# A change to a kernel

A Trainium2 kernel in Tile. Each change is traced through the code before it is run; then its result is given, and at the end why.

## The inputs

From the reference program:

~~~python
D_MODEL = 1024
BATCH = 1
SEQ = 256
DEPTH = 1
CHUNK = 64
Q_BLOCK = 128
EPS = 1e-6
MLSTM_HEADS = 4
MLSTM_HD = D_MODEL // MLSTM_HEADS
MLSTM_W = MLSTM_HEADS * MLSTM_HD
CONV_K = 4
DIFF_HEADS = 8
DIFF_HD = D_MODEL // (2 * DIFF_HEADS)
DIFF_W = DIFF_HEADS * 2 * DIFF_HD
RET_HEADS = 4
RET_HD = D_MODEL // RET_HEADS
RET_W = RET_HEADS * RET_HD
FFN_HIDDEN = -(-8 * D_MODEL // (3 * 256)) * 256
IN_SIZES = (MLSTM_W, MLSTM_W, MLSTM_W, MLSTM_W, MLSTM_HEADS, MLSTM_HEADS,
            DIFF_W, DIFF_W, DIFF_W,
            RET_W, RET_W, RET_W, RET_W,
            3 * D_MODEL)
N_IN = sum(IN_SIZES)
DEPTH_2 = 2
GRID_W = 64
CTX_LEN = 256
N_MIXERS = 2
N_A = (DEPTH_2 + 1) // 2
N_B = DEPTH_2 // 2
D_MIX = D_MODEL
CHUNK_2 = 128
CM_GROUPS = 8
CM_GROUP_DIM = D_MIX // CM_GROUPS
SSM_GROUP = 16
SSM_GROUPS = D_MIX // SSM_GROUP
SSM_STATE = 64
PEER_HEADS = 8
PEER_KEYS = 128
PEER_EXPERTS = PEER_KEYS * PEER_KEYS
PEER_TOPK = 16
PEER_DKEY = 512
PEER_DHALF = PEER_DKEY // 2
def setup_inputs(seed=0):
    out = dict(first_inputs(seed))
    for name, value in second_inputs(seed + 1).items():
        if name != "x":
            out[name + "_2"] = value
    return out
def setup_inputs(seed=0):
    import zlib
    import numpy as np
    out = dict(_drawn_inputs(seed))
    spreads = {}
    factors = {'ctx_2': 64.0,
     'c_ctx_2': 64.0,
     'ada_b_2': 4.336,
     'norm1_g_2': 8.0,
     'norm2_g_2': 8.0,
     'final_g_2': 7.388,
     'cm_ln_g_2': 8.0,
     'cm_ln_b_2': 8.0,
     'cm_b_s_2': 8.0,
     'ssm_lam_re_2': 64.0,
     'ssm_lam_im_2': 44.328,
     'ssm_log_step_2': 56.384,
     'ssm_b_re_2': 64.0,
     'ssm_b_im_2': 64.0,
     'ssm_c_re_2': 64.0,
     'ssm_c_im_2': 64.0,
     'peer_w_q_2': 5.151,
     'peer_keys_2': 5.132,
     'peer_u_2': 5.716,
     'peer_v_2': 5.097}
    for name, (base, spread) in spreads.items():
        noise = np.random.default_rng([zlib.crc32(name.encode()), seed]).standard_normal(out[name].shape)
        drawn = base * np.exp(spread * noise) if base else spread * noise
        out[name] = __import__('jax').numpy.asarray(drawn.astype(out[name].dtype))
    for name, factor in factors.items():
        out[name] = (out[name] * factor).astype(out[name].dtype)
    return out
~~~

## The kernel

This version passes the check below. Parts that the changes do not touch are left out, as marked.

~~~python
import math
from contextlib import ExitStack
import numpy as np
import concourse.bass as bass
import concourse.tile as tile
from concourse import bacc, mybir
from concourse._compat import with_exitstack
from concourse.bass_utils import run_bass_kernel_spmd
F32 = mybir.dt.float32
F32R = mybir.dt.float32r
I32 = mybir.dt.int32
U32 = mybir.dt.uint32
# ... lines 13 to 15 left out
P = 128
S = 256
D = 1024
KD = 8
NT = 2
EPS = 1e-6
BIG = 3.0e38
FH = 22
# ... lines 24 to 29 stand in the diff
    def __init__(self, c, src, n, size=4096):
        self.per = n // 2
        self.tiles = []
        self.n = 2048 // self.per
        for h in range(2):
# ... lines 35 to 37 left out
            t = c.wp.tile([P, 2048], F32, tag="w", name="w")
            c.nc.sync.dma_start(t[:, : hi - lo], src[:, lo:hi])
# ... lines 40 to 50 left out
        self.I = I
# ... lines 52 to 54 left out
        self.lo_pool = 0.0
    def clone(self, **pools):
        c = Ctx(self.tc, self.I, {})
        c.__dict__.update(self.__dict__)
        c.__dict__.update(pools)
        return c
    def low(self):
        return self.tc.high_priority(-LOW)
    def ps(self, pool=None):
        return (pool or self.psum).tile([P, 512], F32, tag="b", name="psb")
    def w(self, src, n, size=4096):
        return Weights(self, src, n, size)
    def half(self):
        return self.tmp.tile([P, 512], F32, tag="half", name="half")
    def setup(self):
        nc, I, pers = self.nc, self.I, self.pers
# ... lines 71 to 74 left out
        self.ident = load("ident", [P, P])
        self.adab = load("ada_b_t", [P, 2, 48])
        self.ng = load("norm_g_t", [P, 2, 2, KD])
        cv = load("cvec", [P, KD, 2])
        self.sc = pers.tile([P, KD, 2], F32, name="sc")
# ... lines 80 to 82 left out
    def evac(self, out, in_, scale=None, bias=None, eng=None):
        nc = self.nc
        if eng is None:
            self.flip ^= 1
            eng = "a" if self.flip else "v"
        if eng == "a":
            if scale is None and bias is None:
                nc.scalar.copy(out, in_)
            elif bias is None:
                nc.scalar.mul(out, in_, scale)
            else:
                nc.scalar.activation(out, in_, AF.Identity, bias=bias, scale=1.0 if scale is None else scale)
        else:
            if scale is None and bias is None:
                nc.vector.tensor_copy(out, in_)
            elif bias is None:
                nc.vector.tensor_scalar(out, in_, scale, None, ALU.mult)
            elif scale is None:
                nc.vector.tensor_scalar(out, in_, bias, None, ALU.add)
            else:
                nc.vector.tensor_scalar(out, in_, scale, bias, ALU.mult, ALU.add)
# ... lines 104 to 119 left out
    def transpose_tok(self, src, dst, scale=None, bias=None, eng=None):
# ... lines 121 to 148 left out
    def norm_feat(self, src, scale, bias, put, perm=False):
        nc = self.nc
        r = self.rstd(self.sumsq([[src[:, t, cc * 512 : (cc + 1) * 512] for cc in range(2)] for t in range(NT)]), D, NT)
        for t in range(NT):
            for cc in range(2):
                xh = self.rows_scaled(src, r, t, cc)
                ps = self.ps()
                for b in range(4):
                    nc.tensor.transpose(ps[:, b * P : (b + 1) * P], xh[:, b * P : (b + 1) * P], self.ident)
                full = self.half().rearrange("p (b s) -> p b s", b=4)
                for b in range(4):
                    k = 4 * cc + b
                    o, i = full[:, b, :], ps[:, b * P : (b + 1) * P]
                    if perm:
                        o = o.rearrange("p (a j) -> p a j", a=4)
                        i = i.rearrange("p (j a) -> p a j", a=4)
                    self.evac(o, i, scale=scale[:, k : k + 1], bias=None if bias is None else bias[:, k : k + 1])
                put(t, cc, full)
    def norm_h3(self, pool, src, scale, bias=None, perm=False):
        hh, hl = (pool.tile([P, KD, S], F32R, tag=f"hs{j}", name=f"hs{j}") for j in range(2))
        def put(t, cc, full):
            o = (slice(None), slice(4 * cc, 4 * cc + 4), slice(t * P, (t + 1) * P))
            self.nc.scalar.copy(hh[o], full)
            self.nc.vector.tensor_tensor(hl[o], full, hh[o].bitcast(F32), ALU.subtract)
        self.norm_feat(src, scale, bias, put, perm)
        return hh, hl
    def transpose_h3(self, pool, src, tags, scale=None):
# ... lines 176 to 194 left out
    def split(self, src, pool=None, tag="sp", n=1024, bufs=SPLB):
# ... lines 196 to 201 left out
        eng = nc.vector
# ... lines 203 to 207 left out
    def mm_tok(self, ps, w, hT, t):
        for k in range(KD):
            self.nc.tensor.matmul(ps, hT[:, k, t * P : (t + 1) * P], w[k], start=k == 0, stop=k == KD - 1)
    def mm3_tok(self, w, h3, pool=None):
        hh, hl = h3
        mm = self.nc.tensor.matmul
        outs = [self.ps(pool) for _ in range(NT)]
# ... lines 215 to 238 left out
def first_block(c, x):
    nc, I = c.nc, c.I
    tc = c.tc
    with ExitStack() as ctx:
        b1 = ctx.enter_context(tc.tile_pool(name="b1", bufs=1))
        g = b1.tile([P, 4, KD], F32, name="gains")
        nc.scalar.dma_start(g, I["norm_gains_t"])
        h3 = c.norm_h3(b1, x, g[:, 0, :])
# ... lines 247 to 285 left out
        with tc.tile_pool(name="ml", bufs=1) as ml:
# ... lines 287 to 320 left out
            gt = ml.tile([P, NT, 2, 4], F32, name="gt")
# ... lines 322 to 344 left out
            den = ml.tile([P, NT, 4], F32, name="den")
# ... lines 346 to 391 left out
        with tc.tile_pool(name="rt", bufs=1) as rt:
# ... lines 393 to 433 left out
        with ExitStack() as dctx:
# ... lines 435 to 441 left out
            with tc.tile_pool(name="lm", bufs=1) as lm:
                lmb = lm.tile([P, 4, 64], F32, name="lmb")
                nc.scalar.dma_start(lmb, I["diff_lambda"].partition_broadcast(P))
                pr = lm.tile([P, 2, 64], F32, name="pr")
# ... lines 446 to 514 left out
        ob = ctx.enter_context(tc.tile_pool(name="ob", bufs=1))
        gb = ob.tile([P, 2, D], F32, name="gb")
        for j in range(2):
            nc.scalar.dma_start(gb[:, j, :], I["norm_gains"][2 * j + 1 : 2 * j + 2, :].partition_broadcast(P))
        def add_norm(acc, j):
            r = c.rstd(c.sumsq(acc), D, NT)
            for t in range(NT):
                for cc in range(2):
                    cs = slice(cc * 512, (cc + 1) * 512)
                    tt = c.half()
                    nc.vector.scalar_tensor_tensor(tt, acc[t][cc], r[:, t : t + 1], gb[:, j, cs], ALU.mult, ALU.mult)
                    nc.vector.tensor_tensor(x[:, t, cs], x[:, t, cs], tt, ALU.add)
        y3 = c.transpose_h3(b1, y, ("hs0", "hs1"))
        acc = [[None, None], [None, None]]
        for cc in range(2):
            outs = c.mm3_tok(c.w(I["w_out_t"][cc], KD), y3)
            for t in range(NT):
                acc[t][cc] = outs[t]
        add_norm(acc, 0)
        h3 = c.norm_h3(b1, x, g[:, 2, :])
        acc = [[c.ps() for _ in range(2)] for _ in range(NT)]
        fh = {}
        SKEW = 1
        with tc.tile_pool(name="ff", bufs=1) as fp:
            for i in range(FH + SKEW):
# ... lines 540 to 546 stand in the diff
                    nc.scalar.activation(sl, ps[:, :S], AF.Silu)
                    nc.vector.tensor_tensor(sl, sl, ps[:, S : 2 * S], ALU.mult)
                    fh[i] = c.split(sl, fp, "fs", S, SKEW + 2)
                f = i - SKEW
# ... lines 551 to 557 left out
def acc_mm(c, acc, a3, b3, first, last):
    for t in range(NT):
        ts_ = slice(t * P, (t + 1) * P)
# ... lines 561 to 566 left out
def modulation(c, layer, pool):
    nc, I = c.nc, c.I
    modT = pool.tile([P, 48, 2], F32, tag="modT", name="modT", bufs=2)
    for ch in range(12):
        wt = c.w(I["ada_w_t"][layer, ch], KD)
        ps = c.ps()
        for k in range(KD):
            nc.tensor.matmul(ps[:2, :], c.sc[:, k, :], wt[k], start=k == 0, stop=k == KD - 1)
        row = c.half()[:2, :]
        c.evac(row, ps[:2, :])
        pt = c.ps()
        for b in range(4):
            nc.tensor.transpose(pt[:, b * 2 : b * 2 + 2], row[:, b * P : (b + 1) * P], c.ident[:2, :2])
        ab = c.adab[:, layer, ch * 4 : ch * 4 + 4].unsqueeze(2).to_broadcast([P, 4, 2])
        nc.vector.tensor_tensor(
            modT[:, ch * 4 : ch * 4 + 4, :], pt[:, :8].rearrange("p (b j) -> p b j", b=4), ab, ALU.add
        )
    return modT
def norm_scale(c, modT, j, which, gain):
    a = c.pers.tile([P, KD], F32, tag="nscale", name="nscale", bufs=4)
    i = 1 if which == 0 else 4
    c.nc.vector.scalar_tensor_tensor(a, modT[:, i * 8 : i * 8 + 8, j], 1.0, gain, ALU.add, ALU.mult)
    i -= 1
    return a, modT[:, i * 8 : i * 8 + 8, j]
def gate_bcast(c, modT, j, which, pool, tag="gate"):
    nc = c.nc
    i = 2 if which == 0 else 5
    g = pool.tile([P, D], F32, tag=tag, name="gate", bufs=1)
    for half in range(2):
        ps = c.ps()
        for b in range(4):
            col = modT[:, i * 8 + half * 4 + b, j : j + 1].to_broadcast([P, P])
            nc.tensor.matmul(ps[:, b * P : (b + 1) * P], col, c.ident, start=True, stop=True)
        c.evac(g[:, half * 512 : (half + 1) * 512], ps)
    return g
def gated_add(c, x, gate, t, cc, val):
    nc = c.nc
    cs = slice(cc * 512, (cc + 1) * 512)
    tt = c.half()
    nc.vector.tensor_tensor(tt, val, gate[:, cs], ALU.mult)
    nc.vector.tensor_tensor(x[:, t, cs], x[:, t, cs], tt, ALU.add)
def chunk_mixer(c, hp, h3, x, gate):
    nc, I = c.nc, c.I
    with c.tc.tile_pool(name="cm", bufs=1) as cm:
# ... lines 611 to 652 left out
        for cc in range(2):
# ... lines 654 to 656 left out
def fuse_keys(c, layer, pool):
    nc, I = c.nc, c.I
    md = c.dram.tile([4, P, 4096], F32, name=f"wqk{layer}")
    for h in range(8):
        wt = c.w(I["wq_t"][layer, h], 2)
        dst = md[h // 2].rearrange("p (k j m) -> p k j m", k=KD, j=4)
        for a in range(2):
            ks = pool.tile([P, 2, P], F32, tag="ks", name="ks", bufs=2)
            nc.sync.dma_start(ks, I["keys_t"][layer, h, :, a])
            st = pool.tile([P, KD, P], F32, tag="mst", name="mst", bufs=1)
            wv = wt[a].rearrange("p (t d) -> p t d", t=2)
            for k4 in range(2):
                ps = c.ps()
                for b in range(4):
                    k = 4 * k4 + b
                    for kt in range(2):
                        nc.tensor.matmul(
                            ps[:, b * P : (b + 1) * P], wv[:, kt, k * P : (k + 1) * P], ks[:, kt, :],
                            start=kt == 0, stop=kt == 1,
                        )
                nc.scalar.copy(st[:, 4 * k4 : 4 * k4 + 4, :], ps.rearrange("p (b m) -> p b m", b=4))
            nc.scalar.dma_start(dst[:, :, 2 * (h % 2) + a, :], st)
    return md
def peer_route(c, md, h3, pool):
    nc, I = c.nc, c.I
    ids = pool.tile([P, NT, P], F32, tag="pids", name="pids")
    gts = pool.tile([P, NT, P], F32, tag="pgts", name="pgts")
    with c.tc.tile_pool(name="rt", bufs=1) as rp:
        v16 = rp.tile([P, 2, NT, 8, 16], F32, name="v16")
        i16 = rp.tile([P, 2, NT, 8, 16], U32, name="i16")
        for hp in range(4):
# ... lines 688 to 700 left out
        for dst, src in ((cand, va), (cid, fi)):
# ... lines 702 to 712 left out
        ti = rp.tile([P, NT * 8, 16], U32, name="ti")
# ... lines 714 to 729 left out
        sm = rp.tile([P, NT * 8], F32, name="gsum")
        nc.vector.tensor_reduce(sm, gv, AX.X, ALU.add)
        nc.vector.reciprocal(sm, sm)
        nc.vector.tensor_tensor(gv, gv, sm.unsqueeze(2).to_broadcast([P, NT * 8, 16]), ALU.mult)
    return ids, gts
# ... lines 735 to 740 left out
    nc.vector.max(v[:, 8:16], s2[:, :n])
    nc.vector.max_index(i[:, 8:16], v[:, 8:16], s2[:, :n])
def peer_sparse(c, h, idx, gts, x, gate, sp):
# ... lines 744 to 750 stand in the diff
        return gt
    for t in range(NT):
        acc = sp.tile([P, D], F32, tag="pacc", name="pacc")
        nc.vector.memset(acc, 0.0)
        for hd in range(8):
            hs = slice(hd * 16, hd * 16 + 16)
            for s in range(hd * 16, hd * 16 + 16):
                gt = gather(I["peer_u_rows"], t, s)
                nc.vector.tensor_tensor_reduce(
                    out=gt, in0=gt, in1=h[:, t, :], scale=1.0, scalar=0.0, op0=ALU.mult, op1=ALU.add,
                    accum_out=act[:, t, s : s + 1],
                )
            nc.scalar.activation(act[:, t, hs], act[:, t, hs], AF.Gelu_apprx_tanh)
            nc.vector.tensor_tensor(act[:, t, hs], act[:, t, hs], gts[:, t, hs], ALU.mult)
            for s in range(hd * 16, hd * 16 + 16):
                gt = gather(I["peer_v_rows"], t, s)
                nc.vector.scalar_tensor_tensor(acc, gt, act[:, t, s : s + 1], acc, ALU.mult, ALU.add)
        g = gate(sp, "gat_g")
        for cc in range(2):
            gated_add(c, x, g, t, cc, acc[:, cc * 512 : (cc + 1) * 512])
GQ = 8
NQ = P // GQ
RES = 2
NB = 16
def peer_dense(c, layer, h3, md, x, gate, hp, between=None, ahead=0):
    nc, I = c.nc, c.I
    tc = c.tc
    with ExitStack() as ctx:
# ... lines 779 to 783 left out
        sl = pg.tile([P, 3, S], F32, name="slots")
        with tc.tile_pool(name="pi", bufs=1) as pi:
            ids, gts = peer_route(c, md, h3, pi)
            with tc.tile_pool(name="pk", bufs=1) as pk:
# ... lines 788 to 800 left out
        with tc.tile_pool(name="pr", bufs=1) as pr:
            for nb in range(NB):
                stg = pr.tile([P, NQ - RES, GQ, 16], F32, tag="gstg", name="gstg", bufs=2)
                for n4 in range(4):
# ... lines 805 to 811 left out
                    for i in range(4):
                        n = n0 + i
                        o1 = pr.tile([P, P], F32, tag="o1", name="o1", bufs=6)
                        eng = nc.gpsimd if n % 8 in POOL1 else nc.vector
                        eng.tensor_scalar(o1, c.iota128, sl[:, 0, n : n + 1], sl[:, 2, n : n + 1], ALU.is_equal, ALU.mult)
                        nc.tensor.matmul(ps[:, i * P : (i + 1) * P], o2[:, i, :], o1, start=True, stop=True)
                    ns = slice(n4 * 4, n4 * 4 + 4)
                    pv = ps.rearrange("p (n q k) -> p q k n", n=4, q=NQ)
                    for q in range(RES):
                        nc.scalar.copy(gq[q][:, nb, :, ns], pv[:, q])
                    nc.scalar.copy(
                        stg.rearrange("p q k n -> p (q k) n")[:, :, ns],
# ... lines 824 to 831 stand in the diff
        wsp = {}
        A = {}
        G = {}
        def up(k):
# ... lines 836 to 842 stand in the diff
            A[k] = w
        def mid(k):
            q = k // GQ
# ... lines 846 to 872 left out
TWO_PI = 2.0 * math.pi
CW1 = 6.28125
CW2 = 0.0019350051879882812
CW3 = TWO_PI - CW1 - CW2
LN2_HI = 0.693145751953125
LN2_LO = math.log(2.0) - LN2_HI
# ... lines 879 to 885 stand in the diff
    md = c.dram.tile([NS, P, NP * 512], F32, name="ssm_m")
# ... lines 887 to 1062 stand in the diff
    uv = uT.rearrange("p t (q j) -> p t q j", q=32)
    for q in range(pairs.start // NP, pairs.stop // NP):
        m = c.w(md[q], 2, NP * 512).tiles[0].rearrange("p (a j m) -> p a j m", a=NP, j=4)
        for p2 in range(NP // 2):
            ps = c.ps()
            for a in range(2):
                for j in range(4):
                    c.nc.tensor.matmul(
                        ps[:, (a * 4 + j) * 64 : (a * 4 + j + 1) * 64], m[:, p2 * 2 + a, j, :],
                        uv[:, :, q * NP + p2 * 2 + a, :], start=True, stop=True,
                    )
            pr = q * NP + p2 * 2 - pairs.start
            c.evac(Sx[:, pr : pr + 2].rearrange("p a d r j -> p (a d r j)"), ps, eng="a")
# ... lines 1076 to 1082 left out
def ssm_scan_x(c, mats, Sx, H):
    nc = c.nc
    A1, A2 = mats[0], mats[1]
    for i in range(63):
        t1 = c.sm.tile([P, 32, 2, 2], F32, tag="st1", name="st1", bufs=2)
        t2 = c.sm.tile([P, 32, 2, 2], F32, tag="st2", name="st2", bufs=2)
# ... lines 1089 to 1092 left out
def ssm_scan_ctx(c, pool, mats, Sx, last, pairs):
    nc = c.nc
    n = pairs.stop - pairs.start
    A1, A2 = mats[0][:, pairs], mats[1][:, pairs]
    cur = None
    for i in range(64):
# ... lines 1099 to 1102 left out
        else:
            t1 = pool.tile([P, n, 2, 2], F32, tag="st1", name="st1", bufs=2)
            t2 = pool.tile([P, n, 2, 2], F32, tag="st2", name="st2", bufs=2)
            nc.vector.tensor_tensor(t1, A1, cur, ALU.mult)
            nc.vector.tensor_tensor(t2, A2, _view(cur, 1, [[4, n], [2, 2], [-1, 2]]), ALU.mult)
            nc.vector.tensor_tensor(t1, t1, s, ALU.add)
            nc.vector.tensor_tensor(out, t1, t2, ALU.add)
        cur = out
    nc.vector.tensor_copy(last[:, pairs], cur)
def ssm_ctx(c, mats, modT, ctx, last, pool):
    nc, I = c.nc, c.I
    a, b = norm_scale(c, modT, 1, 0, c.ng[:, 1, 0, :])
    hT = pool.tile([P, KD, S], F32, tag="big", name="chT")
    c.norm_feat(
        ctx, a, b, lambda t, cc, f: c.evac(hT[:, 4 * cc : 4 * cc + 4, t * P : (t + 1) * P], f, eng="a"), perm=True
    )
# ... lines 1119 to 1131 stand in the diff
        Sx = pool.tile([P, 16, 2, 2, 64], F32, tag="big", name="cSx")
        ssm_inject(c, mats, uT, Sx, pairs)
        ssm_scan_ctx(c, pool, mats, Sx, last, pairs)
def ssm_mixer(c, mats, modT, x, gate, last):
    nc, I = c.nc, c.I
    with c.tc.tile_pool(name="sx", bufs=1) as sx:
# ... lines 1138 to 1140 left out
        with c.tc.tile_pool(name="sn", bufs=1) as sn:
            a, b = norm_scale(c, modT, 0, 0, c.ng[:, 1, 0, :])
            h3 = c.norm_h3(sn, x, a, b, perm=True)
            for cc in range(2):
                outs = c.mm3_tok(c.w(I["ssm_w_in_t"][cc], KD), h3)
# ... lines 1146 to 1149 left out
        with c.tc.tile_pool(name="sy", bufs=1) as sy:
# ... lines 1151 to 1177 left out
        with c.tc.tile_pool(name="so", bufs=1) as so:
# ... lines 1179 to 1198 left out
            for cc in range(2):
# ... lines 1200 to 1205 left out
                pv = c.mm3_tok(c.w(I["ssm_w_out_t"][cc], KD), y3)
                for t in range(NT):
                    nc.vector.tensor_tensor(sgs[t], sgs[t], pv[t], ALU.mult)
                    gated_add(c, x, gate, t, cc, sgs[t])
@with_exitstack
def tile_block(ctx: ExitStack, tc: tile.TileContext, I, out):
    nc = tc.nc
    pool = lambda name, bufs, **k: ctx.enter_context(tc.tile_pool(name=name, bufs=bufs, **k))
    pers = pool("pers", 1)
    PS = bass.MemoryType.PSUM
    c = Ctx(
# ... lines 1217 to 1223 stand in the diff
    c.setup()
    x = pers.tile([P, NT, D], F32, name="x")
    nc.scalar.dma_start(x, I["x"].rearrange("(t p) d -> p t d", p=P))
# ... lines 1227 to 1289 stand in the diff
        a, b = norm_scale(c, mod1, 0, 1, c.ng[:, 1, 1, :])
        peer_dense(c, 1, c.norm_h3(p, x, a, b), md1, x, lambda pl: gate_bcast(c, mod1, 0, 1, pl), p, None, 32)
    with tc.tile_pool(name="fin", bufs=1) as p:
        fg = c.bcast_row(p, I["final_g"], D, "fg")
# ... lines 1294 to 1299 left out
def kernel(**inputs):
# ... lines 1301 to 1303 left out
    I = {
        k: nc.dram_tensor(k, v.shape, mybir.dt.from_np(v.dtype), kind="ExternalInput").ap() for k, v in arrays.items()
    }
# ... lines 1307 to 1310 left out
    return np.asarray(r.results[0]["out"]).reshape(1, S, D)
def _kt(w, n=512):
    K, N = w.shape
    a = w.reshape(K // P, P, N // n, n).transpose(2, 1, 0, 3)
    return np.ascontiguousarray(a.reshape(N // n, P, (K // P) * n))
def _fk(w):
# ... lines 1317 to 1322 stand in the diff
    return np.ascontiguousarray(np.moveaxis(a, -1, 0))
def constants():
    f = np.float32
    c = {}
    c["ident"] = np.eye(P, dtype=f)
# ... lines 1328 to 1330 left out
    lg = np.log(1.0 - 2.0 ** (-5.0 - np.arange(4, dtype=np.float64)))
    rel = np.arange(S)[None, :] - np.arange(P)[:, None]
    dec = np.where(rel[:, None, :] >= 0, np.exp(lg[None, :, None] * np.maximum(rel, 0)[:, None, :]), 0.0) / 16.0
# ... lines 1334 to 1352 left out
        return np.concatenate([np.sin(ang), np.cos(ang)], axis=-1)
# ... lines 1354 to 1356 left out
def second_layout(i):
# ... lines 1358 to 1372 left out
    k = j["peer_keys"].reshape(2, 8, 2, P, 2, P)
    o["keys_t"] = np.ascontiguousarray(k.transpose(0, 1, 5, 2, 4, 3))
    o["peer_u_rows"] = np.ascontiguousarray(j["peer_u"][0])
    o["peer_v_rows"] = np.ascontiguousarray(j["peer_v"][0])
    u = j["peer_u"].reshape(2, 32, 4, P, KD, P)
    o["peer_u_t"] = np.ascontiguousarray(u.transpose(0, 1, 5, 2, 4, 3).reshape(2, 32, P, 4096))
    v = j["peer_v"].reshape(2, 32, 4, P, D)
    o["peer_v_t"] = np.ascontiguousarray(v.transpose(0, 1, 3, 2, 4).reshape(2, 32, P, 4096))
    def gp(a):
        a = a.reshape((2, 32, 2, 64) + a.shape[3:])
        a = np.moveaxis(a, (2, 3), (0, 1))
        return a.reshape((P,) + a.shape[2:])
    ls = np.broadcast_to(j["ssm_log_step"][0][:, :, None], (2, 64, 64))
# ... lines 1386 to 1395 stand in the diff
    return o
def first_layout(i):
    o = {}
    o["x"] = np.ascontiguousarray(i["x"][0])
    g = i["norm_gains"][0]
    o["norm_gains"] = np.ascontiguousarray(g)
# ... lines 1402 to 1406 left out
    o["w_gate"] = np.ascontiguousarray(w[:, 4096:4104].reshape(KD, P, 8).transpose(1, 0, 2))
    o["conv_t"] = np.ascontiguousarray(i["mlstm_conv"][0].reshape(4, 16, P).transpose(2, 1, 0))
# ... lines 1409 to 1419 left out
~~~

## The check

Each version is built for the chip and then run in the instruction-level simulator with its race detector on. The run must end, and the outputs must be finite and agree with the reference within bounds. A version can fail by a data race, a semaphore race, a deadlock, NaN or inf, wrong values, a read of memory that it has not written, or a refusal by the build. The simulator fills memory that was never written with NaN and refuses most reads of bytes that still belong to an earlier tile. Tile gives a tile its slot at its first write; tiles of one tag take their slots in the order in which the code first writes them, while other ready work may be reordered; a deadlock over slots is found when the kernel is built.

## Change 1, to the kernel above

~~~diff
--- before.py
+++ after.py
@@ -24,6 +24,7 @@
 LOW = 10**7
 SPLB = 3
 POOL1 = (1, 5)
+GAT = 2
 CAND = [16, 8, 5, 4, 3, 2, 2, 2] + [1] * 8
 NCAND = sum(CAND)
 class Weights:
@@ -540,7 +541,7 @@
                 if i < FH:
                     if i % 2 == 0:
                         wi = c.w(I["w_ffn_in_f"][i // 2], 4)
-                    ps = c.ps()
+                    ps = c.ps(c.psum2)
                     for a in range(2):
                         c.mm3_feat(ps[:, a * S : (a + 1) * S], wi[2 * (i % 2) + a], h3)
                     sl = fp.tile([P, S], F32, tag="fg", name="fg", bufs=2)
@@ -744,7 +745,7 @@
     nc, I = c.nc, c.I
     act = sp.tile([P, NT, P], F32, name="act")
     def gather(tab, t, s):
-        gt = sp.tile([P, D], F32, tag="gat", name="gat", bufs=3)
+        gt = sp.tile([P, D], F32, tag="gat", name="gat", bufs=GAT)
         nc.gpsimd.indirect_dma_start(
             out=gt, out_offset=None, in_=tab, in_offset=bass.IndirectOffsetOnAxis(ap=idx[:, t, s : s + 1], axis=0)
         )
@@ -824,8 +825,8 @@
                         ps.rearrange("p (n k) -> p k n", n=4)[:, RES * GQ :, :],
                     )
                 nc.sync.dma_start(spill[:, :, nb, :].rearrange("q p f -> p q f"), stg.rearrange("p q k n -> p q (k n)"))
-            if between is not None:
-                between()
+        if between is not None:
+            between()
         acc = [[c.ps() for _ in range(2)] for _ in range(NT)]
         NBLK = P
         SKEW = 2
@@ -836,7 +837,7 @@
             nonlocal ub
             if k % 4 == 0:
                 ub = c.w(I["peer_u_t"][layer, k // 4], 4)
-            ps = c.ps()[:, :S]
+            ps = c.ps(c.psum2)[:, :S]
             c.mm3_feat(ps, ub[k % 4], h3)
             w = pd.tile([P, S], F32, tag="pw", name="pw", bufs=2 + ahead)
             nc.scalar.activation(w, ps, AF.Gelu_apprx_tanh)
@@ -879,7 +880,7 @@
 MAGIC = 12582912.0
 NP = 4
 NS = 32 // NP
-def ssm_build(c, pool, side=None):
+def ssm_build(c, pool, sb):
     nc, I, tc = c.nc, c.I, c.tc
     A1 = pool.tile([P, 32, 2, 2], F32, name="A1")
     A2 = pool.tile([P, 32, 2, 2], F32, name="A2")
@@ -887,176 +888,173 @@
     gd = c.dram.tile([NS, P, NP * 512], F32, name="ssm_g")
     td = c.dram.tile([P, 4096], F32, name="ssm_t")
     eng = nc.gpsimd
-    with tc.tile_pool(name="sb", bufs=1, side=side) as sb:
-        W = 64
-        par = sb.tile([P, 3, W], F32, name="par")
-        nc.scalar.dma_start(par, I["ssm_par"])
-        lr, li = par[:, 0], par[:, 1]
-        b = sb.tile([P, 2, W, 16], F32, name="sbb")
-        cc_ = sb.tile([P, 2, W, 16], F32, name="scc")
-        nc.scalar.dma_start(b, I["ssm_b_t"])
-        nc.scalar.dma_start(cc_, I["ssm_c_t"])
-        def small(name):
-            return sb.tile([P, W], F32, name=name)
-        def tt(o, a, bb, op):
-            eng.tensor_tensor(o, a, bb, op)
-        step, mag, phi, k, r, t1, t2 = (small(f"s{i}") for i in range(7))
-        xi = sb.tile([P, W], I32, name="xi")
-        def exp(o, x, n, q):
-            nc.vector.tensor_scalar(x, x, 88.0, -87.0, ALU.min, ALU.max)
-            nc.vector.tensor_scalar(n, x, 1.0 / math.log(2.0), MAGIC, ALU.mult, ALU.add)
-            nc.vector.tensor_scalar(n, n, -MAGIC, None, ALU.add)
-            nc.vector.scalar_tensor_tensor(q, n, -LN2_HI, x, ALU.mult, ALU.add)
-            nc.vector.scalar_tensor_tensor(q, n, -LN2_LO, q, ALU.mult, ALU.add)
-            nc.vector.tensor_scalar(o, q, 1.0 / 5040.0, None, ALU.mult)
-            for f in (720.0, 120.0, 24.0, 6.0, 2.0, 1.0):
-                nc.vector.scalar_tensor_tensor(o, o, 1.0 / f, q, ALU.add, ALU.mult)
-            nc.vector.tensor_scalar(o, o, 1.0, None, ALU.add)
-            nc.vector.tensor_scalar(n, n, 127.0, None, ALU.add)
-            nc.vector.tensor_copy(xi, n)
-            nc.vector.tensor_scalar(xi, xi, 23, None, ALU.logical_shift_left)
-            nc.vector.tensor_tensor(o, o, xi.bitcast(F32), ALU.mult)
-        exp(step, par[:, 2], t1, t2)
-        tt(mag, lr, step, ALU.mult)
-        nc.vector.tensor_copy(phi, mag)
-        exp(mag, phi, t1, t2)
-        tt(phi, li, step, ALU.mult)
-        nc.vector.tensor_scalar(k, phi, 1.0 / TWO_PI, MAGIC, ALU.mult, ALU.add)
-        nc.vector.tensor_scalar(k, k, -MAGIC, None, ALU.add)
-        nc.vector.scalar_tensor_tensor(r, k, -CW1, phi, ALU.mult, ALU.add)
-        nc.vector.scalar_tensor_tensor(r, k, -CW2, r, ALU.mult, ALU.add)
-        nc.vector.scalar_tensor_tensor(r, k, -CW3, r, ALU.mult, ALU.add)
-        nc.vector.tensor_scalar(r, r, 3.1415925, -3.1415925, ALU.min, ALU.max)
-        sn, hs = small("sn"), small("hs")
-        nc.scalar.activation(sn, r, AF.Sin)
-        nc.scalar.activation(hs, r, AF.Sin, scale=0.5)
-        tt(hs, hs, hs, ALU.mult)
-        nc.vector.tensor_scalar(hs, hs, -2.0, 1.0, ALU.mult, ALU.add)
-        pw = sb.tile([P, 5, 2, W], F32, name="pw")
-        tt(pw[:, 1, 0], mag, hs, ALU.mult)
-        tt(pw[:, 1, 1], mag, sn, ALU.mult)
-        ar, ai = pw[:, 1, 0], pw[:, 1, 1]
-        den, am1 = small("den"), small("am1")
-        cr, ci = small("cr"), small("ci")
-        tt(t1, lr, lr, ALU.mult)
-        tt(t2, li, li, ALU.mult)
-        tt(den, t1, t2, ALU.add)
-        nc.vector.reciprocal(den, den)
-        nc.vector.tensor_scalar(am1, ar, -1.0, None, ALU.add)
-        tt(t1, am1, lr, ALU.mult)
-        tt(t2, ai, li, ALU.mult)
-        tt(cr, t1, t2, ALU.add)
-        tt(cr, cr, den, ALU.mult)
-        tt(t1, ai, lr, ALU.mult)
-        tt(t2, am1, li, ALU.mult)
-        tt(ci, t1, t2, ALU.subtract)
-        tt(ci, ci, den, ALU.mult)
-        def cmul(ore, oim, xr, xi, yr, yi, w1, w2):
-            tt(w1, xr, yr, ALU.mult)
-            tt(w2, xi, yi, ALU.mult)
-            tt(ore, w1, w2, ALU.subtract)
-            tt(w1, xr, yi, ALU.mult)
-            tt(w2, xi, yr, ALU.mult)
-            tt(oim, w1, w2, ALU.add)
-        for n in (2, 3, 4):
-            cmul(pw[:, n, 0], pw[:, n, 1], pw[:, n - 1, 0], pw[:, n - 1, 1], ar, ai, t1, t2)
-        for j in range(2):
-            src = pw[:, 4, j].rearrange("p (d q) -> p q d", d=2)
-            if j == 0:
-                nc.vector.tensor_copy(A1[:, :, :, 0], src)
-                nc.vector.tensor_copy(A1[:, :, :, 1], src)
+    W = 64
+    par = sb.tile([P, 3, W], F32, name="par")
+    nc.scalar.dma_start(par, I["ssm_par"])
+    lr, li = par[:, 0], par[:, 1]
+    def small(name):
+        return sb.tile([P, W], F32, name=name)
+    def tt(o, a, bb, op):
+        eng.tensor_tensor(o, a, bb, op)
+    step, mag, phi, k, r, t1, t2 = (small(f"s{i}") for i in range(7))
+    xi = sb.tile([P, W], I32, name="xi")
+    def exp(o, x, n, q):
+        nc.vector.tensor_scalar(x, x, 88.0, -87.0, ALU.min, ALU.max)
+        nc.vector.tensor_scalar(n, x, 1.0 / math.log(2.0), MAGIC, ALU.mult, ALU.add)
+        nc.vector.tensor_scalar(n, n, -MAGIC, None, ALU.add)
+        nc.vector.scalar_tensor_tensor(q, n, -LN2_HI, x, ALU.mult, ALU.add)
+        nc.vector.scalar_tensor_tensor(q, n, -LN2_LO, q, ALU.mult, ALU.add)
+        nc.vector.tensor_scalar(o, q, 1.0 / 5040.0, None, ALU.mult)
+        for f in (720.0, 120.0, 24.0, 6.0, 2.0, 1.0):
+            nc.vector.scalar_tensor_tensor(o, o, 1.0 / f, q, ALU.add, ALU.mult)
+        nc.vector.tensor_scalar(o, o, 1.0, None, ALU.add)
+        nc.vector.tensor_scalar(n, n, 127.0, None, ALU.add)
+        nc.vector.tensor_copy(xi, n)
+        nc.vector.tensor_scalar(xi, xi, 23, None, ALU.logical_shift_left)
+        nc.vector.tensor_tensor(o, o, xi.bitcast(F32), ALU.mult)
+    exp(step, par[:, 2], t1, t2)
+    tt(mag, lr, step, ALU.mult)
+    nc.vector.tensor_copy(phi, mag)
+    exp(mag, phi, t1, t2)
+    tt(phi, li, step, ALU.mult)
+    nc.vector.tensor_scalar(k, phi, 1.0 / TWO_PI, MAGIC, ALU.mult, ALU.add)
+    nc.vector.tensor_scalar(k, k, -MAGIC, None, ALU.add)
+    nc.vector.scalar_tensor_tensor(r, k, -CW1, phi, ALU.mult, ALU.add)
+    nc.vector.scalar_tensor_tensor(r, k, -CW2, r, ALU.mult, ALU.add)
+    nc.vector.scalar_tensor_tensor(r, k, -CW3, r, ALU.mult, ALU.add)
+    nc.vector.tensor_scalar(r, r, 3.1415925, -3.1415925, ALU.min, ALU.max)
+    sn, hs = small("sn"), small("hs")
+    nc.scalar.activation(sn, r, AF.Sin)
+    nc.scalar.activation(hs, r, AF.Sin, scale=0.5)
+    tt(hs, hs, hs, ALU.mult)
+    nc.vector.tensor_scalar(hs, hs, -2.0, 1.0, ALU.mult, ALU.add)
+    pw = sb.tile([P, 5, 2, W], F32, name="pw")
+    tt(pw[:, 1, 0], mag, hs, ALU.mult)
+    tt(pw[:, 1, 1], mag, sn, ALU.mult)
+    ar, ai = pw[:, 1, 0], pw[:, 1, 1]
+    den, am1 = small("den"), small("am1")
+    cr, ci = small("cr"), small("ci")
+    tt(t1, lr, lr, ALU.mult)
+    tt(t2, li, li, ALU.mult)
+    tt(den, t1, t2, ALU.add)
+    nc.vector.reciprocal(den, den)
+    nc.vector.tensor_scalar(am1, ar, -1.0, None, ALU.add)
+    tt(t1, am1, lr, ALU.mult)
+    tt(t2, ai, li, ALU.mult)
+    tt(cr, t1, t2, ALU.add)
+    tt(cr, cr, den, ALU.mult)
+    tt(t1, ai, lr, ALU.mult)
+    tt(t2, am1, li, ALU.mult)
+    tt(ci, t1, t2, ALU.subtract)
+    tt(ci, ci, den, ALU.mult)
+    def cmul(ore, oim, xr, xi, yr, yi, w1, w2):
+        tt(w1, xr, yr, ALU.mult)
+        tt(w2, xi, yi, ALU.mult)
+        tt(ore, w1, w2, ALU.subtract)
+        tt(w1, xr, yi, ALU.mult)
+        tt(w2, xi, yr, ALU.mult)
+        tt(oim, w1, w2, ALU.add)
+    for n in (2, 3, 4):
+        cmul(pw[:, n, 0], pw[:, n, 1], pw[:, n - 1, 0], pw[:, n - 1, 1], ar, ai, t1, t2)
+    for j in range(2):
+        src = pw[:, 4, j].rearrange("p (d q) -> p q d", d=2)
+        if j == 0:
+            nc.vector.tensor_copy(A1[:, :, :, 0], src)
+            nc.vector.tensor_copy(A1[:, :, :, 1], src)
+        else:
+            nc.vector.tensor_scalar(A2[:, :, :, 0], src, -1.0, None, ALU.mult)
+            nc.vector.tensor_copy(A2[:, :, :, 1], src)
+    mt = sb.tile([P, NP, 2, 2, 4, 2, 16], F32, name="mt")
+    gb = sb.tile([P, NP, 2, 2, 5, 2, 16], F32, name="gb")
+    eng.memset(mt, 0.0)
+    eng.memset(gb, 0.0)
+    shp = [P, 2, NP, 16]
+    for q in range(NS):
+        b = sb.tile([P, 2, 2, NP, 16], F32, tag="sbb", name="sbb", bufs=2)
+        cc_ = sb.tile([P, 2, 2, NP, 16], F32, tag="scc", name="scc", bufs=2)
+        nc.scalar.dma_start(b, I["ssm_b_t"][q])
+        nc.scalar.dma_start(cc_, I["ssm_c_t"][q])
+        def bc(v):
+            v = v.rearrange("p (d q) -> p d q", d=2)[:, :, q * NP : (q + 1) * NP]
+            return v.unsqueeze(3).to_broadcast(shp)
+        w1 = sb.tile(shp, F32, tag="w1", name="w1", bufs=2)
+        w2 = sb.tile(shp, F32, tag="w2", name="w2", bufs=2)
+        cur = None
+        for n in range(4):
+            nx = sb.tile([P, 2, 2, NP, 16], F32, tag="pb", name="pb", bufs=2)
+            if n == 0:
+                cmul(nx[:, 0], nx[:, 1], bc(cr), bc(ci), b[:, 0], b[:, 1], w1, w2)
             else:
-                nc.vector.tensor_scalar(A2[:, :, :, 0], src, -1.0, None, ALU.mult)
-                nc.vector.tensor_copy(A2[:, :, :, 1], src)
-        mt = sb.tile([P, NP, 2, 2, 4, 2, 16], F32, name="mt")
-        gb = sb.tile([P, NP, 2, 2, 5, 2, 16], F32, name="gb")
-        eng.memset(mt, 0.0)
-        eng.memset(gb, 0.0)
-        shp = [P, 2, NP, 16]
-        for q in range(NS):
-            def cut(v):
-                return v.rearrange("p (d q) c -> p d q c", d=2)[:, :, q * NP : (q + 1) * NP, :]
-            def bc(v):
-                v = v.rearrange("p (d q) -> p d q", d=2)[:, :, q * NP : (q + 1) * NP]
-                return v.unsqueeze(3).to_broadcast(shp)
-            w1 = sb.tile(shp, F32, tag="w1", name="w1", bufs=2)
-            w2 = sb.tile(shp, F32, tag="w2", name="w2", bufs=2)
-            cur = None
-            for n in range(4):
-                nx = sb.tile([P, 2, 2, NP, 16], F32, tag="pb", name="pb", bufs=2)
-                if n == 0:
-                    cmul(nx[:, 0], nx[:, 1], bc(cr), bc(ci), cut(b[:, 0]), cut(b[:, 1]), w1, w2)
-                else:
-                    cmul(nx[:, 0], nx[:, 1], cur[:, 0], cur[:, 1], bc(ar), bc(ai), w1, w2)
-                cur = nx
-                for d in range(2):
-                    ti = 3 - n if d == 0 else n
-                    for g2 in range(2):
-                        hp = slice(g2 * 64, g2 * 64 + 64)
-                        for ri in range(2):
-                            c.evac(mt[hp, :, d, ri, ti, g2, :], cur[hp, ri, d], eng="a")
-            cur = None
-            for n in range(5):
-                nx = sb.tile([P, 2, 2, NP, 16], F32, tag="pb", name="pb", bufs=2)
-                if n == 0:
-                    nc.vector.tensor_copy(nx[:, 0], cut(cc_[:, 0]))
-                    nc.vector.tensor_copy(nx[:, 1], cut(cc_[:, 1]))
-                else:
-                    cmul(nx[:, 0], nx[:, 1], cur[:, 0], cur[:, 1], bc(ar), bc(ai), w1, w2)
-                cur = nx
-                for d in range(2):
-                    bi = n if d == 0 else 4 - n
-                    for g2 in range(2):
-                        hp = slice(g2 * 64, g2 * 64 + 64)
-                        nc.scalar.copy(gb[hp, :, d, 0, bi, g2, :], cur[hp, 0, d])
-                        nc.scalar.mul(gb[hp, :, d, 1, bi, g2, :], cur[hp, 1, d], -1.0)
-            ms = sb.tile([P, NP, 4, P], F32, tag="ms", name="ms", bufs=2)
-            ts_ = sb.tile([P, NP, 4, 32], F32, tag="ts", name="ts")
-            eng.memset(ts_, 0.0)
-            for pr in range(NP):
-                ps = c.ps()
-                for d in range(2):
+                cmul(nx[:, 0], nx[:, 1], cur[:, 0], cur[:, 1], bc(ar), bc(ai), w1, w2)
+            cur = nx
+            for d in range(2):
+                ti = 3 - n if d == 0 else n
+                for g2 in range(2):
+                    hp = slice(g2 * 64, g2 * 64 + 64)
                     for ri in range(2):
-                        j = d * 2 + ri
-                        nc.tensor.transpose(
-                            ps[:, j * P : (j + 1) * P], mt[:, pr, d, ri].rearrange("p a g c -> p (a g c)"), c.ident
-                        )
-                c.evac(ms[:, pr], ps.rearrange("p (j m) -> p j m", j=4))
-            nc.scalar.dma_start(md[q], ms.rearrange("p a j m -> p (a j m)"))
+                        c.evac(mt[hp, :, d, ri, ti, g2, :], cur[hp, ri, d], eng="a")
+        cur = None
+        for n in range(5):
+            nx = sb.tile([P, 2, 2, NP, 16], F32, tag="pb", name="pb", bufs=2)
+            if n == 0:
+                nc.vector.tensor_copy(nx[:, 0], cc_[:, 0])
+                nc.vector.tensor_copy(nx[:, 1], cc_[:, 1])
+            else:
+                cmul(nx[:, 0], nx[:, 1], cur[:, 0], cur[:, 1], bc(ar), bc(ai), w1, w2)
+            cur = nx
             for d in range(2):
-                b0 = 1 if d == 0 else 0
-                for ri in range(2):
-                    nc.scalar.dma_start(
-                        gd[q].rearrange("p (a d r m) -> p a d r m", a=NP, d=2, r=2)[:, :, d, ri],
-                        gb[:, :, d, ri, b0 : b0 + 4].rearrange("p a t g c -> p a (t g c)"),
-                    )
-            rep = sb.tile([P, NP, 2, 2, 4, 32], F32, tag="ms", name="rep", bufs=2)
+                bi = n if d == 0 else 4 - n
+                for g2 in range(2):
+                    hp = slice(g2 * 64, g2 * 64 + 64)
+                    nc.scalar.copy(gb[hp, :, d, 0, bi, g2, :], cur[hp, 0, d])
+                    nc.scalar.mul(gb[hp, :, d, 1, bi, g2, :], cur[hp, 1, d], -1.0)
+        ms = sb.tile([P, NP, 4, P], F32, tag="ms", name="ms", bufs=2)
+        ts_ = sb.tile([P, NP, 4, 32], F32, tag="ts", name="ts")
+        eng.memset(ts_, 0.0)
+        for pr in range(NP):
+            ps = c.ps()
             for d in range(2):
                 for ri in range(2):
-                    src = mt[:, :, d, ri, 3 if d == 0 else 0].rearrange("p a g c -> p a (g c)")
-                    c.evac(rep[:, :, d, ri], src.unsqueeze(2).to_broadcast([P, NP, 4, 32]))
-            for pr2 in range(NP // 2):
-                ps = c.ps()
-                for j in range(2):
-                    pr = pr2 * 2 + j
-                    for d in range(2):
-                        b0 = 0 if d == 0 else 1
-                        for ri in range(2):
-                            nc.tensor.matmul(
-                                ps[:, (d * 2 + j) * P : (d * 2 + j + 1) * P],
-                                rep[:, pr, d, ri].rearrange("p t m -> p (t m)"),
-                                gb[:, pr, d, ri, b0 : b0 + 4].rearrange("p t g c -> p (t g c)"),
-                                start=ri == 0, stop=ri == 1,
-                            )
-                pv = ps.rearrange("p (d j t m) -> p d j t m", d=2, j=2, t=4)
-                for r4 in range(4):
-                    rp = slice(r4 * 32, r4 * 32 + 32)
-                    o = ts_[rp, pr2 * 2 : pr2 * 2 + 2]
-                    nc.vector.tensor_copy(o[:, :, r4:4, :], pv[rp, 0, :, 0 : 4 - r4, :])
-                    nc.vector.tensor_tensor(
-                        o[:, :, 0 : r4 + 1, :], o[:, :, 0 : r4 + 1, :], pv[rp, 1, :, 3 - r4 : 4, :], ALU.add
+                    j = d * 2 + ri
+                    nc.tensor.transpose(
+                        ps[:, j * P : (j + 1) * P], mt[:, pr, d, ri].rearrange("p a g c -> p (a g c)"), c.ident
                     )
-            nc.scalar.dma_start(td[:, q * NP * P : (q + 1) * NP * P], ts_.rearrange("p a t m -> p (a t m)"))
+            c.evac(ms[:, pr], ps.rearrange("p (j m) -> p j m", j=4))
+        nc.scalar.dma_start(md[q], ms.rearrange("p a j m -> p (a j m)"))
+        for d in range(2):
+            b0 = 1 if d == 0 else 0
+            for ri in range(2):
+                nc.scalar.dma_start(
+                    gd[q].rearrange("p (a d r m) -> p a d r m", a=NP, d=2, r=2)[:, :, d, ri],
+                    gb[:, :, d, ri, b0 : b0 + 4].rearrange("p a t g c -> p a (t g c)"),
+                )
+        rep = sb.tile([P, NP, 2, 2, 4, 32], F32, tag="ms", name="rep", bufs=2)
+        for d in range(2):
+            for ri in range(2):
+                src = mt[:, :, d, ri, 3 if d == 0 else 0].rearrange("p a g c -> p a (g c)")
+                c.evac(rep[:, :, d, ri], src.unsqueeze(2).to_broadcast([P, NP, 4, 32]))
+        for pr2 in range(NP // 2):
+            ps = c.ps()
+            for j in range(2):
+                pr = pr2 * 2 + j
+                for d in range(2):
+                    b0 = 0 if d == 0 else 1
+                    for ri in range(2):
+                        nc.tensor.matmul(
+                            ps[:, (d * 2 + j) * P : (d * 2 + j + 1) * P],
+                            rep[:, pr, d, ri].rearrange("p t m -> p (t m)"),
+                            gb[:, pr, d, ri, b0 : b0 + 4].rearrange("p t g c -> p (t g c)"),
+                            start=ri == 0, stop=ri == 1,
+                        )
+            pv = ps.rearrange("p (d j t m) -> p d j t m", d=2, j=2, t=4)
+            for r4 in range(4):
+                rp = slice(r4 * 32, r4 * 32 + 32)
+                o = ts_[rp, pr2 * 2 : pr2 * 2 + 2]
+                nc.vector.tensor_copy(o[:, :, r4:4, :], pv[rp, 0, :, 0 : 4 - r4, :])
+                nc.vector.tensor_tensor(
+                    o[:, :, 0 : r4 + 1, :], o[:, :, 0 : r4 + 1, :], pv[rp, 1, :, 3 - r4 : 4, :], ALU.add
+                )
+        nc.scalar.dma_start(td[:, q * NP * P : (q + 1) * NP * P], ts_.rearrange("p a t m -> p (a t m)"))
     return A1, A2, md, gd, td
 def ssm_inject(c, mats, uT, Sx, pairs):
     md = mats[2]
@@ -1119,13 +1117,11 @@
     uT = pool.tile([P, NT, D], F32, name="cuT")
     for cc in range(2):
         wt = c.w(I["ssm_w_in_t"][cc], KD)
-        outs = [c.ps() for _ in range(NT)]
-        for k in range(KD):
-            for t in range(NT):
-                nc.tensor.matmul(outs[t], hT[:, k, t * P : (t + 1) * P], wt[k], start=k == 0, stop=k == KD - 1)
         for t in range(NT):
+            ps = c.ps()
+            c.mm_tok(ps, wt, hT, t)
             u = c.half()
-            c.evac(u, outs[t], eng="a")
+            c.evac(u, ps, eng="a")
             nc.vector.transpose(uT[:, t, cc * 512 : (cc + 1) * 512], u)
     for hf in range(2):
         pairs = slice(hf * 16, hf * 16 + 16)
@@ -1217,7 +1213,7 @@
         tc, I,
         dict(
             pers=pers, wp=pool("wp", 5), sm=pool("sm", 4), tmp=pool("tmp", 4), spl=pool("spl", 1),
-            psum=pool("ps", 6, space=PS), psum2=pool("ps2", 2, space=PS),
+            psum=pool("ps", 5, space=PS), psum2=pool("ps2", 2, space=PS),
             dram=pool("dram", 1, space=bass.MemoryType.DRAM),
         ),
     )
@@ -1227,63 +1223,62 @@
     xc = pers.tile([P, NT, D], F32, name="xc")
     nc.scalar.dma_start(xc, I["ctx"].rearrange("(t p) d -> p t d", p=P))
     last = pers.tile([P, 32, 2, 2], F32, name="last")
-    bg = c.clone(psum=c.psum2, tmp=pool("tmp2", 1))
+    bg = c.clone(psum=pool("ps3", 1, space=PS), tmp=pool("tmp2", 1))
     mod0 = modulation(c, 0, pers)
+    with tc.tile_pool(name="sb", bufs=1, side="right") as sb:
+        with c.low():
+            mats = ssm_build(bg.clone(psum=c.psum2), pers, sb)
+        with tc.tile_pool(name="c0", bufs=1) as p:
+            a, b = norm_scale(c, mod0, 1, 0, c.ng[:, 0, 0, :])
+            chunk_mixer(c, p, c.norm_h3(p, xc, a, b), xc, gate_bcast(c, mod0, 1, 0, p))
+        with tc.tile_pool(name="fk", bufs=1) as p:
+            md0 = fuse_keys(c, 0, p)
+    rside = ExitStack()
+    sp = rside.enter_context(tc.tile_pool(name="sp", bufs=1, side="right"))
+    idx = sp.tile([P, NT, P], I32, name="idx")
+    gts = sp.tile([P, NT, P], F32, name="gts")
+    h = sp.tile([P, NT, D], F32, name="htok")
+    with tc.tile_pool(name="c1", bufs=1) as p:
+        a, b = norm_scale(c, mod0, 1, 1, c.ng[:, 0, 1, :])
+        h3 = [p.tile([P, KD, S], F32R, name=f"hs{j}") for j in range(2)]
+        def put(t, cc, full):
+            o = (slice(None), slice(4 * cc, 4 * cc + 4), slice(t * P, (t + 1) * P))
+            nc.scalar.copy(h3[0][o], full)
+            nc.vector.tensor_tensor(h3[1][o], full, h3[0][o].bitcast(F32), ALU.subtract)
+            ps = c.ps()
+            for k in range(4):
+                nc.tensor.transpose(ps[:, k * P : (k + 1) * P], full[:, k, :], c.ident)
+            c.evac(h[:, t, cc * 512 : (cc + 1) * 512], ps)
+        c.norm_feat(xc, a, b, put)
+        ids, g0 = peer_route(c, md0, h3, p)
+        nc.vector.tensor_copy(idx, ids)
+        nc.vector.tensor_copy(gts, g0)
+        mod1 = modulation(c, 1, pers)
+        md1 = fuse_keys(c, 1, p)
     with c.low():
-        mats = ssm_build(bg, pers, side="right")
-    with tc.tile_pool(name="c0", bufs=1) as p:
-        a, b = norm_scale(c, mod0, 1, 0, c.ng[:, 0, 0, :])
-        chunk_mixer(c, p, c.norm_h3(p, xc, a, b), xc, gate_bcast(c, mod0, 1, 0, p))
-    with tc.tile_pool(name="fk", bufs=1) as p:
-        md0 = fuse_keys(c, 0, p)
-    with tc.tile_pool(name="sp", bufs=1, side="right") as sp:
-        idx = sp.tile([P, NT, P], I32, name="idx")
-        gts = sp.tile([P, NT, P], F32, name="gts")
-        h = sp.tile([P, NT, D], F32, name="htok")
-        with tc.tile_pool(name="c1", bufs=1) as p:
-            a, b = norm_scale(c, mod0, 1, 1, c.ng[:, 0, 1, :])
-            h3 = [p.tile([P, KD, S], F32R, name=f"hs{j}") for j in range(2)]
-            def put(t, cc, full):
-                o = (slice(None), slice(4 * cc, 4 * cc + 4), slice(t * P, (t + 1) * P))
-                nc.scalar.copy(h3[0][o], full)
-                nc.vector.tensor_tensor(h3[1][o], full, h3[0][o].bitcast(F32), ALU.subtract)
-                ps = c.ps()
-                for k in range(4):
-                    nc.tensor.transpose(ps[:, k * P : (k + 1) * P], full[:, k, :], c.ident)
-                c.evac(h[:, t, cc * 512 : (cc + 1) * 512], ps)
-            c.norm_feat(xc, a, b, put)
-            ids, g0 = peer_route(c, md0, h3, p)
-            nc.vector.tensor_copy(idx, ids)
-            nc.vector.tensor_copy(gts, g0)
+        peer_sparse(bg, h, idx, gts, xc, lambda pl, tag: gate_bcast(bg, mod0, 1, 1, pl, tag), sp)
+    c.lo_pool = 0.6
+    first_block(c, x)
+    c.lo_pool = 0.25
+    for t in range(NT):
+        for cc in range(2):
+            cs = slice(cc * 512, (cc + 1) * 512)
+            pos = c.half()
+            nc.scalar.dma_start(pos, I["pos"][t * P : (t + 1) * P, cs])
+            nc.vector.tensor_tensor(x[:, t, cs], x[:, t, cs], pos, ALU.add)
+    with tc.tile_pool(name="x0", bufs=1) as p:
+        a, b = norm_scale(c, mod0, 0, 0, c.ng[:, 0, 0, :])
+        chunk_mixer(c, p, c.norm_h3(p, x, a, b), x, gate_bcast(c, mod0, 0, 0, p))
+    c.lo_pool = 0.0
+    def ssm_c():
+        rside.close()
+        sc = rside.enter_context(tc.tile_pool(name="sc", bufs=1, side="right"))
         with c.low():
-            peer_sparse(bg, h, idx, gts, xc, lambda pl, tag: gate_bcast(bg, mod0, 1, 1, pl, tag), sp)
-        c.lo_pool = 0.6
-        first_block(c, x)
-        c.lo_pool = 0.25
-        for t in range(NT):
-            for cc in range(2):
-                cs = slice(cc * 512, (cc + 1) * 512)
-                pos = c.half()
-                nc.scalar.dma_start(pos, I["pos"][t * P : (t + 1) * P, cs])
-                nc.vector.tensor_tensor(x[:, t, cs], x[:, t, cs], pos, ALU.add)
-        with tc.tile_pool(name="x0", bufs=1) as p:
-            a, b = norm_scale(c, mod0, 0, 0, c.ng[:, 0, 0, :])
-            chunk_mixer(c, p, c.norm_h3(p, x, a, b), x, gate_bcast(c, mod0, 0, 0, p))
-        later = {}
-        def between():
-            later["mod1"] = modulation(c, 1, pers)
-            with tc.tile_pool(name="fk", bufs=1) as p:
-                later["md1"] = fuse_keys(c, 1, p)
-        c.lo_pool = 0.0
-    with tc.tile_pool(name="sc", bufs=1, side="right") as sc:
-        def ssm_c():
-            between()
-            with c.low():
-                ssm_ctx(bg.clone(wp=sc, tmp=sc), mats, later["mod1"], xc, last, sc)
-        with tc.tile_pool(name="x1", bufs=1) as p:
-            a, b = norm_scale(c, mod0, 0, 1, c.ng[:, 0, 1, :])
-            peer_dense(c, 0, c.norm_h3(p, x, a, b), md0, x, lambda pl: gate_bcast(c, mod0, 0, 1, pl), p, ssm_c)
-    mod1, md1 = later["mod1"], later["md1"]
+            ssm_ctx(bg.clone(wp=sc, tmp=sc), mats, mod1, xc, last, sc)
+    with tc.tile_pool(name="x1", bufs=1) as p:
+        a, b = norm_scale(c, mod0, 0, 1, c.ng[:, 0, 1, :])
+        peer_dense(c, 0, c.norm_h3(p, x, a, b), md0, x, lambda pl: gate_bcast(c, mod0, 0, 1, pl), p, ssm_c, 15)
+    rside.close()
     with tc.tile_pool(name="x2", bufs=1) as p:
         ssm_mixer(c, mats, mod1, x, gate_bcast(c, mod1, 0, 0, p), last)
     with tc.tile_pool(name="x3", bufs=1) as p:
@@ -1317,6 +1312,8 @@
     K, N = w.shape
     a = w.reshape(KD, P, N // 512, 4, P).transpose(2, 1, 3, 0, 4)
     return np.ascontiguousarray(a.reshape(N // 512, P, 4096))
+def _by_pairs(v):
+    return np.ascontiguousarray(v.reshape(P, 2, 2, NS, NP, 16).transpose(3, 0, 1, 2, 4, 5))
 def _vec(v):
     a = np.asarray(v)
     a = a.reshape(a.shape[:-1] + (-1, P))
@@ -1386,10 +1383,10 @@
     par = np.stack([gp(j["ssm_lam_re"][0]), gp(j["ssm_lam_im"][0]), gp(ls)], axis=1)
     o["ssm_par"] = np.ascontiguousarray(par.reshape(P, 3, 64))
     b = np.stack([gp(j["ssm_b_re"][0]), gp(j["ssm_b_im"][0])], axis=1)
-    o["ssm_b_t"] = np.ascontiguousarray(b.reshape(P, 2, 64, 16))
+    o["ssm_b_t"] = _by_pairs(b)
     cr, ci = (np.swapaxes(j[n][0], -1, -2) for n in ("ssm_c_re", "ssm_c_im"))
     cc = np.stack([gp(cr), gp(ci)], axis=1)
-    o["ssm_c_t"] = np.ascontiguousarray(cc.reshape(P, 2, 64, 16))
+    o["ssm_c_t"] = _by_pairs(cc)
     o["ssm_d"] = np.ascontiguousarray(j["ssm_d"])
     o["ssm_w_in_t"] = _kt(j["ssm_w_in"][0])
     o["ssm_w_out_t"] = _kt(j["ssm_w_out"][0])
~~~

### Trace

**1. Hunks in order.**
- `GAT = 2`: new constant, replaces `bufs=3` on tag "gat" in `sp`.
- FFN loop in `first_block`: `ps` moves to `c.psum2`.
- `peer_dense`: `between()` moves out of `with tc.tile_pool(name="pr")`.
- `up(k)`: `ps` moves to `c.psum2`.
- `ssm_build`: takes an open pool `sb`. `b` and `cc_` become tags "sbb"/"scc", two buffers, loaded per `q`.
- `ssm_ctx`: the two-bank `outs`, k outside t, becomes one `ps` per `t` through `c.mm_tok`.
- Pools: "ps" 6 to 5, new "ps3" with 1 buffer; `bg.psum` is now ps3.
- `tile_block`: `sb` spans c0 and fk; mod1 and md1 move into c1; `sp` lives in the ExitStack `rside`; `sc` opens inside `ssm_c`; `ahead` becomes 15.
- Host: `_by_pairs` for `ssm_b_t` and `ssm_c_t`.

**2. PSUM total.** 5 + 2 + 1 = 8 tiles, each `[P, 512]` F32 = 2048 bytes = one bank. The Trainium skill's PSUM page gives 8 banks per partition, so the count fits exactly.

**3. FFN banks.** Is 5 enough? `acc = [[c.ps() for _ in range(2)] for _ in range(NT)]` holds 4 of 5 for the loop. The working `ps` rotates over the 2 banks of psum2, and its readers are the `Silu` and the multiply by `ps[:, S : 2 * S]`, both in the same trip. Earlier, `add_norm(acc, 0)` needs 4 from two `mm3_tok` calls; 4 ≤ 5. In `peer_dense`, acc again takes 4 and `up` uses psum2. The banks used by `mid` are not printed.

**4. Gather with two slots.** One gather is live per trip: DMA into `gt`, one vector instruction reads it, then the next. `gat` needs one slot; two still overlap. The reader of trip s frees the slot for s+2. No cycle.

**5. Host layout.** `gp` returns (128, d=2, 32, 16); the stack on axis 1 gives (128, ri, d, 32, 16). `reshape(P, 2, 2, NS, NP, 16)` splits 32 into 8 × 4, and `transpose(3, 0, 1, 2, 4, 5)` gives (8, 128, ri, d, 4, 16). `I["ssm_b_t"][q]` is then `[P, 2, 2, NP, 16]`, the tile's shape. The old `cut` took pairs q·4 to q·4+3 for each d: q=0 takes 0–3, q=3 takes 12–15, q=7 takes 28–31. The same values arrive. `b[:, 0]` is `[P, 2, 4, 16]`, equal to `shp`.

**6. `ssm_build` slots.** `b` is read only at n=0 of the first chain, `cc_` only at n=0 of the second; with two buffers, q+2 waits on readers of q, all of them earlier. `psum=c.psum2` gives 2 banks, and each `ps` is evacuated before the next but one is written. Later psum2 tiles queue behind these, but nothing in `ssm_build` needs a later tile.

**7. Pool stack on the right.** `sb` closes before `sp` opens. In `ssm_c`, `rside.close()` ends `sp`, and the same ExitStack accepts `sc` afterwards, since `close` empties it and leaves it usable. The pools of `peer_dense` at lines 779 to 783 are not printed, so whether one sits on the right side is not visible.

**8. mod1 and md1.** `mod1 = modulation(c, 1, pers)` and `md1 = fuse_keys(c, 1, p)` precede every use, including `ssm_ctx(..., mods1...)`, whose actual argument is `mod1`. modT has `bufs=2`, so mod0 and mod1 coexist.

**9. bg with one bank.** `gate_bcast(bg, ...)`: per half, one `ps`, four matmuls, `c.evac`, then the next. `ssm_inject`: one `ps`, eight 64-column products, `evac`. `norm_feat`: one `ps` per (t, cc), all read by `self.evac` before the next. One bank suffices for each.

**10. `ssm_ctx` projection with one bank.** Do the weights allow t outside k? The call is `ssm_ctx(bg.clone(wp=sc, tmp=sc), ...)`, so `c.wp` is `sc`, opened with `bufs=1`. `Weights.__init__` with n=8 sets `self.per = 4`, and `for h in range(2)` makes two tiles by `c.wp.tile([P, 2048], F32, tag="w", name="w")`, with no `bufs` override. Both halves, W0 (k 0–3) and W1 (k 4–7), share one slot of tag "w". The data is 4096 columns per partition (`_kt`: 8 × 512), so both are needed. `__getitem__` is among the unprinted lines, but `per = 4` and 512 columns per k leave W0 room only for four values of k.

**11. Old order by hand, cc=0.** k=0: t=0, t=1; up to k=3: t=1. That is W0's last reader. W0 is released, W1's DMA takes the slot, and k=4 to 7 follow. Two `outs` banks were open, available in psum2. The order works with one slot.

**12. New order by hand, cc=0.** t=0: `c.mm_tok(ps, wt, hT, t)` runs k=0,1,2,3 on W0, then k=4 needs W1. W1's first write is its `dma_start`, which needs the single "w" slot. The slot is freed only when every accessor of W0 is done. Accessors include t=1, k=0..3, because `for t in range(NT)` reuses the same `wt`. Those matmuls write t=1's `ps`, which needs the single ps3 bank. That bank is held by t=0's `ps` until `c.evac(u, ps, eng="a")` reads it, and that evac needs k=7 of t=0, which reads W1.

The ring: W1 DMA → release of W0 → t=1 k=0 → release of t=0's bank → t=0 evac → t=0 k=4..7 → W1 DMA.

**13. Can anything break the ring?** Reordering ready work does not: t=1 k=0 cannot start without a bank, and tiles of tag "b" in ps3 are first written in code order. The earlier gate and `norm_feat` tiles finish first and leave one bank, not two. Low priority only delays the work. The tag "w" slot of `sc` belongs to this pool alone, so the five buffers of the main "wp" do not help. The second trip, cc=1, is never reached.

**14. Space, briefly.** `pw` grows from 2 to 17 buffers of 1 KiB, while `sp` or `sc` stands on the right. `sc` holds "big" 16 KiB, cuT 8, "w" 8, half 2 and small tiles. The total in `peer_dense` includes unprinted tiles and cannot be formed. A space refusal is possible but not shown.

**15. Weighing.** Layout, PSUM count, gather and `ssm_build` changes close. The ring of step 12 is fixed by slot counts and program order, so it holds on every schedule and would be reported while slots are assigned at build. Unseen risks, space and the right-side pool order, rank below it. The forecast is a deadlock over the "w" slot of `sc` together with the single ps3 bank.

Verdict before the run: it deadlocks (chance of passing: 3 in 100).

### Result

The version deadlocked.

~~~text
DeadlockException: Deadlock detected!
Tile w_16202 (needed by I-16203, InstDMACopy from kernel.py::40) is waiting for a slot of tag 'w' (without tag= or offset=, a tile's tag is its name) of pool 'sc' (bufs=1); all of that tag's slots are held by w_16200.
Tile psb_24605 (needed by I-24606, InstMatmult from kernel.py::1068) is waiting for a slot of tag 'b' of pool 'ps' (bufs=5); all of that tag's slots are held by psb_24551, psb_24561, psb_24573, psb_24583, psb_24595.
Tile w_24703 (needed by I-24704, InstDMACopy from kernel.py::40) is waiting for a slot of tag 'w' (without tag= or offset=, a tile's tag is its name) of pool 'wp' (bufs=5); all of that tag's slots are held by w_24593, w_24615, w_24637, w_24659, w_24681.
Tile psb_16216 (needed by I-16217, InstMatmult from kernel.py::211) is waiting for a slot of tag 'b' of pool 'ps3' (bufs=1); all of that tag's slots are held by psb_16204.
If the tiles on a line above must be live at the same time, raise bufs= for their tag or give some of them another tag.
  line 1303, in kernel: with tile.TileContext(nc) as tc:
~~~

## Trying a fix

Step 12 found it: w_16202 is W1, barred by W0 (w_16200) in `sc`; psb_16216 is the `ps` of t=1, barred by psb_16204 of t=0. The `ps`/`wp` lines are likely knock-on waits. Each t needs its own weight load; eight banks are spent.

~~~diff
--- before.py
+++ after.py
@@ -1117,6 +1117,6 @@
     uT = pool.tile([P, NT, D], F32, name="cuT")
     for cc in range(2):
-        wt = c.w(I["ssm_w_in_t"][cc], KD)
         for t in range(NT):
+            wt = c.w(I["ssm_w_in_t"][cc], KD)
             ps = c.ps()
             c.mm_tok(ps, wt, hT, t)
~~~

W0 of each t now has only that t's k=0 to 3 as readers, so W1 gets the slot, k=4 to 7 finish and the bank is evacuated before t=1. No tile, slot or bank is added; weight loads rise from four to eight. The `ps` line in `ssm_inject` could be a separate wait on unprinted code, but scheduling had passed `peer_dense`, and a stalled `sc` explains it. A pass is likely. Chance of passing: 88 in 100.

The patched version passed the check.

The run confirms that no slot cycle remains and that the two other waits needed no edit of their own; nothing ran on a chip. Reading those waits as knock-on rested on left-out lines. The patch cures the fault, giving up one weight load shared by both t. "No tile, slot or bank is added" is wrong on tiles: four more of tag "w" are allocated, in the same slot. "Each t needs its own weight load" holds only while `sc` keeps one slot of tag "w" and ps3 one bank: a second "w" slot would also break the ring.

## Why change 1 failed

The deciding rule is Tile's: a tile waits for a slot of its tag until the holder's last accessor has run.

The kernel before the change also had `wp=sc` with one slot. Its k-outer loop kept two `outs` open in the two-bank `psum2`, so it finished with the first half before needing the second.

On a chip. The build stops while the instructions are being ordered, so no program exists and nothing reaches a chip.

The trace in hindsight. The forecast before the change's run was right. Step 12 decided it, on the bank count of step 9 and the slot count of step 10. Step 10 leaned on an unprinted `__getitem__`, but the tile width settles it. Steps 3, 7 and 14 left doubts open on unprinted lines: banks in `mid`, right-side pool order and space. The patched version keeps those parts and adds no slot, so its pass settles all three for this check. The trace named no second fault, and the run after the patch showed none.

To carry over. When a loop over k and t is reordered so that one output finishes first, check that every weight piece can be resident at once, that every output can be open at once, or that each output loads its own pieces, in the pools the clone really passes.
